# A change to a kernel

A Trainium2 kernel in Tile. Each change is traced through the code before it is run; then its result is given, and at the end why.

## The inputs

From the reference program:

~~~python
D_MODEL = 1024
BATCH = 1
SEQ = 256
DEPTH = 2
NORM_EPS = 1e-6
MASK_VALUE = -1e30
D_FF = 2816
N_BRANCHES = 4
BRANCH_WIDTH = 512
HG_HEADS = 4
HG_KDIM = 128
HG_VDIM = BRANCH_WIDTH // HG_HEADS
HG_CHUNK = 64
S5_GROUP = 16
S5_GROUPS = BRANCH_WIDTH // S5_GROUP
S5_STATE = 64
S5_DT_MIN = 1e-3
S5_DT_MAX = 1e-1
CONV_CH = BRANCH_WIDTH
CONV_WIDTH = 31
ATT_HEAD_DIM = 128
ATT_CONFIGS = ((128, 1), (512, 4), (2048, 16))
ATT_GROUPS = len(ATT_CONFIGS)
ATT_HEADS_PER_GROUP = BRANCH_WIDTH // ATT_HEAD_DIM
ATT_HEADS = ATT_GROUPS * ATT_HEADS_PER_GROUP
ATT_QBLOCK = 128
ROPE_THETA = 500000.0
ROPE_DIM = ATT_HEAD_DIM // 4
IN_SPLITS = (HG_HEADS * HG_KDIM, HG_HEADS * HG_KDIM, HG_HEADS * HG_VDIM, HG_HEADS * HG_VDIM,
             BRANCH_WIDTH, 2 * CONV_CH, 3 * ATT_HEADS * ATT_HEAD_DIM, N_BRANCHES * D_MODEL)
IN_WIDTH = int(sum(IN_SPLITS))
IN_SPLIT_POINTS = tuple(int(v) for v in np.cumsum(IN_SPLITS)[:-1])
kernel_name = 'hybrid_gated_parallel_mixers'
~~~

The reference program's inputs, by name, type and shape:

~~~text
x: float32 [1, 256, 1024]
positions: int32 [1, 256]
ffn1_norm: float32 [2, 1024]
ffn1_w_gate: float32 [2, 1024, 2816]
ffn1_w_up: float32 [2, 1024, 2816]
ffn1_w_down: float32 [2, 2816, 1024]
mix_norm: float32 [2, 1024]
w_in: float32 [2, 1024, 12288]
hg_lb_logits: float32 [2, 512]
hg_gnorm: float32 [2, 512]
s5_a_re: float32 [2, 32, 64]
s5_a_im: float32 [2, 32, 64]
s5_log_dt: float32 [2, 32]
s5_b_re: float32 [2, 32, 64, 16]
s5_b_im: float32 [2, 32, 64, 16]
s5_c_re: float32 [2, 32, 16, 64]
s5_c_im: float32 [2, 32, 16, 64]
s5_d: float32 [2, 512]
s5_w_glu: float32 [2, 512, 1024]
conv_w: float32 [2, 31, 512]
conv_b: float32 [2, 512]
conv_ln_g: float32 [2, 512]
conv_ln_b: float32 [2, 512]
w_branch: float32 [2, 4, 512, 1024]
w_out: float32 [2, 1024, 1024]
ffn2_norm: float32 [2, 1024]
ffn2_w_gate: float32 [2, 1024, 2816]
ffn2_w_up: float32 [2, 1024, 2816]
ffn2_w_down: float32 [2, 2816, 1024]
final_norm: float32 [1024]
~~~

## The kernel

This version passes the check below. Parts that the changes do not touch are left out, as marked.

~~~python
import math
from collections import deque
from contextlib import ExitStack
import numpy as np
import concourse.bass as bass
import concourse.tile as tile
from concourse import mybir
from concourse._compat import with_exitstack
from concourse.masks import make_identity
F32 = mybir.dt.float32
FR = mybir.dt.float32r
I32 = mybir.dt.int32
# ... lines 13 to 15 left out
P = 128
# ... lines 17 to 21 left out
SC = 128.0 ** -0.5
W_COLS = 12288
# ... lines 24 to 39 stand in the diff
            self.loads += loads
            self.slots += [(base + i, view) for i, view in slots]
        self.left = [0] * len(self.loads)
        for i, _ in self.slots:
            self.left[i] += 1
        self.raw = {}
        self.n_load = self.n_split = self.n_taken = self.n_done = 0
        self.ready = deque()
# ... lines 48 to 50 left out
            raw = self.pool.tile([P, 2048], F32, tag="raw", name=f"raw{self.n_load}", bufs=NRAW)
# ... lines 52 to 56 left out
    def pump(self, n=1):
        for _ in range(n):
# ... lines 59 to 62 left out
            src = view(self.raw[i])
            hi = self.pool.tile([P, 1024], FR, tag="whi", name=f"whi{self.n_split}", bufs=NW)
# ... lines 65 to 72 stand in the diff
            if not self.left[i]:
                del self.raw[i]
            self.load()
    def take(self):
        while not self.ready:
# ... lines 78 to 86 left out
def trunk(ctx, tc, x_in, positions, ffn1_norm, ffn1_w_gate, ffn1_w_up, ffn1_w_down, mix_norm, w_in,
          hg_lb_logits, hg_gnorm, s5_a_re, s5_a_im, s5_log_dt, s5_b_re, s5_b_im, s5_c_re, s5_c_im,
# ... lines 89 to 95 stand in the diff
    dr = ctx.enter_context(tc.tile_pool(name="dr", bufs=1, space=bass.MemoryType.DRAM))
    def const(shape, name, dtype=F32):
        return sb.tile(shape, dtype, tag=name, name=name, bufs=1)
    def H(shape, name, dtype=F32):
        return sb.tile(shape, dtype, tag="heap", name=name, bufs=NHEAP)
    def H2(shape, name, dtype=F32):
        return sb.tile(shape, dtype, tag="half", name=name, bufs=NHALF)
    U8 = mybir.dt.uint8
    def acc_bank(name):
        return ps.tile([P, 512], F32, tag="acc", name=name, bufs=4)
    def tr_bank(name):
        return ps.tile([P, 512], F32, tag="tr", name=name, bufs=2)
    def mx_bank(name):
        return ps.tile([P, 512], F32, tag="mx", name=name, bufs=2)
    def tiny(shape, name, bufs=4):
        return sb.tile(shape, F32, tag=name, name=name, bufs=bufs)
    def split(hi, lo, src, eng_hi=None):
        S.activation(hi, src, AF.Copy)
        V.tensor_tensor(lo, src, hi.bitcast(F32), op=ALU.subtract)
    groups = []
    def rows_of(w, r0, n, c0, w_):
        return w[r0:r0 + n, c0:c0 + w_].rearrange("(k p) f -> p k f", p=P)
    def g_tok(w, pieces):
        loads = []
        for i in range(2):
            parts, at = [], 0
# ... lines 122 to 125 left out
        groups.append((loads, [(i, lambda r, j=j: r[:, 2 * j:2 * j + 2, :]) for i in range(2) for j in range(2)]))
# ... lines 127 to 160 left out
    GLU_ORDER = [(i, 4 + i) for i in range(4)]
    BR_ORDER = [(2 * i, 2 * i + 1) for i in range(4)]
# ... lines 163 to 171 stand in the diff
        for what, *arg in ORDER:
            if what in "ig":
                g_tok(w_in[l], [(SIMPLE[what], 512)])
            elif what in SIMPLE:
                g_feat(w_in[l], SIMPLE[what])
            elif what == "att":
                g_tok(w_in[l], att_runs(arg[0]))
            elif what == "gate":
                for half in range(2):
                    g_feat(w_in[l], C_GATE + 1024 * arg[0] + 512 * half)
            elif what == "glu":
                g_rows_feat(s5_w_glu[l], GLU_ORDER)
            else:
                g_rows_feat(w_branch[l, arg[0]], BR_ORDER)
# ... lines 186 to 211 stand in the diff
    for t in range(2):
        nc.scalar.dma_start(x[t], x_in[0, t * P:(t + 1) * P, :])
# ... lines 214 to 216 left out
    gain_src.append(final_norm)
    gains = {}
    def load_gain(n):
        if n < len(gain_src) and n not in gains:
            g = H([P, DM], f"gain{n}")
            src = gain_src[n]
# ... lines 223 to 234 left out
    for key, src in (("lb", hg_lb_logits), ("cb", conv_b), ("lg", conv_ln_g), ("lbn", conv_ln_b)):
# ... lines 236 to 261 left out
        V.tensor_scalar(k, k, MAGIC, None, op0=ALU.add)
        V.tensor_scalar(k, k, MAGIC, None, op0=ALU.subtract)
# ... lines 264 to 268 left out
    def prepare():
        dd = H([P, 3, 256], "dd", I32)
        di = H([P, 3, 256], "di", I32)
        lev = H2([P, 4, P], "lev", I32)
# ... lines 273 to 325 left out
        src = H2([P, 2, 16], "angc")
# ... lines 327 to 346 left out
        V.tensor_scalar(omlbs, omlb, SC, None, op0=ALU.mult)
# ... lines 348 to 354 left out
        are, aim, ldt = s5p[:, 0:32], s5p[:, 32:64], s5p[:, 64:96]
        dt, xr, mag, th, thr = t5("dt"), t5("xr"), t5("mag"), t5("th"), t5("thr")
        S.activation(dt, ldt, AF.Exp)
        V.tensor_tensor(xr, are, dt, op=ALU.mult)
        V.tensor_tensor(th, aim, dt, op=ALU.mult)
# ... lines 360 to 362 left out
        hs, hc, ab = t5("hs"), t5("hc"), t5("ab")
        S.activation(hs, thr, AF.Sin, scale=0.5)
        V.scalar_tensor_tensor(ab, thr, -1.0, thr, op0=ALU.mult, op1=ALU.max)
        S.activation(hc, ab, AF.Sin, bias=halfpi, scale=-0.5)
        cm1, cth, sth = t5("cm1"), t5("cth"), t5("sth")
        V.scalar_tensor_tensor(cm1, hs, -2.0, hs, op0=ALU.mult, op1=ALU.mult)
        V.tensor_scalar(cth, cm1, 1.0, None, op0=ALU.add)
        V.scalar_tensor_tensor(sth, hs, 2.0, hc, op0=ALU.mult, op1=ALU.mult)
        yield
        em, th2, den, msk = t5("em"), t5("th2"), t5("den"), const([P, 32], "s5msk", I32)
        S.activation(th2, xr, AF.Tanh, scale=0.5)
        V.tensor_scalar(den, th2, -1.0, 1.0, op0=ALU.mult, op1=ALU.add)
        V.tensor_scalar(den, den, 0.25, None, op0=ALU.max)
        V.reciprocal(den, den)
        V.scalar_tensor_tensor(th2, th2, 2.0, den, op0=ALU.mult, op1=ALU.mult)
        V.tensor_scalar(em, mag, -1.0, None, op0=ALU.add)
        V.scalar_tensor_tensor(ab, xr, -1.0, xr, op0=ALU.mult, op1=ALU.max)
        V.tensor_scalar(msk, ab, 0.5, None, op0=ALU.is_lt)
# ... lines 381 to 383 left out
        V.tensor_tensor(m1, em, cth, op=ALU.mult)
        V.tensor_tensor(m1, m1, cm1, op=ALU.add)
        V.tensor_tensor(abim, mag, sth, op=ALU.mult)
        V.tensor_tensor(t1, are, are, op=ALU.mult)
        V.tensor_tensor(t2, aim, aim, op=ALU.mult)
        V.tensor_tensor(den, t1, t2, op=ALU.add)
        V.reciprocal(den, den)
        V.tensor_tensor(t1, m1, are, op=ALU.mult)
        V.tensor_tensor(t2, abim, aim, op=ALU.mult)
        V.tensor_tensor(t1, t1, t2, op=ALU.add)
        V.tensor_tensor(zr, t1, den, op=ALU.mult)
        V.tensor_tensor(t1, abim, are, op=ALU.mult)
        V.tensor_tensor(t2, m1, aim, op=ALU.mult)
        V.tensor_tensor(t1, t1, t2, op=ALU.subtract)
        V.tensor_tensor(zi, t1, den, op=ALU.mult)
# ... lines 399 to 414 stand in the diff
        draw = tiny([16, 2, 16], "draw", 1)
        for k, (bs, cs) in enumerate(((s5_b_re, s5_c_re), (s5_b_im, s5_c_im))):
# ... lines 417 to 439 left out
        V.tensor_tensor(r4, mag, mag, op=ALU.mult)
        V.tensor_tensor(r4, r4, r4, op=ALU.mult)
# ... lines 442 to 450 left out
        for half in range(2):
            hs = slice(4 * half, 4 * half + 4)
            bv = [bb[:, k].rearrange("p (a h) c -> p a h c", a=2)[:, :, hs, None, :] for k in range(2)]
            qv = [pq[:, k].rearrange("p i (a h) -> p a h i", a=2)[:, :, hs, :, None] for k in range(2)]
            for k, op in ((0, ALU.subtract), (1, ALU.add)):
                o, u1, u2 = (H2([P, 4, 2, 4, 16], n) for n in ("b4", "u1", "u2"))
                for a in range(2):
                    V.tensor_tensor(u1[:, :, a], bv[k][:, a].to_broadcast([P, 4, 4, 16]),
                                    qv[0][:, a].to_broadcast([P, 4, 4, 16]), op=ALU.mult)
                    V.tensor_tensor(u2[:, :, a], bv[1 - k][:, a].to_broadcast([P, 4, 4, 16]),
                                    qv[1][:, a].to_broadcast([P, 4, 4, 16]), op=ALU.mult)
                V.tensor_tensor(o, u1, u2, op=op)
                yield
                b = mx_bank(f"b4{half}{k}")
# ... lines 465 to 471 stand in the diff
            b = mx_bank(f"s5c{k}")
            for a in range(4):
                for g in range(2):
                    T.matmul(b[64 * g:64 * g + 64, a * P:(a + 1) * P], craw[:, k, a, :], ident, start=True, stop=True)
# ... lines 476 to 479 left out
        for half in range(2):
            hs = slice(8 * half, 8 * half + 8)
            cv = [ct[:, k, hs, None, :].to_broadcast([P, 8, 4, 16]) for k in range(2)]
            qv = [pw[:, k, 1:5, :].rearrange("p i j -> p j i")[:, hs, :, None].to_broadcast([P, 8, 4, 16])
# ... lines 484 to 494 left out
        for quarter in range(4):
            half, h0 = quarter // 2, 4 * (quarter % 2)
            hs = slice(4 * quarter, 4 * quarter + 4)
# ... lines 498 to 529 left out
        for half in range(2):
            hs = slice(8 * half, 8 * half + 8)
# ... lines 532 to 566 left out
        T.matmul(o, ah, bh, start=first, stop=False)
        T.matmul(o, ah, bl, start=False, stop=False)
        T.matmul(o, al, bh, start=False, stop=last)
    def cols_tok(hT, evac, name, outer=False):
        banks = [acc_bank(f"{name}_t{t}") for t in range(2)]
        slots = []
        def part(t, s):
            hi, lo = slots[s]
            for k in range(2):
                kk = 2 * s + k
                hh, hl = hT[0][kk // 4], hT[1][kk // 4]
                tc_ = slice(t * P, (t + 1) * P)
                mm3(banks[t], hh[:, kk % 4, tc_], hl[:, kk % 4, tc_], hi[:, k, :], lo[:, k, :], kk == 0, kk == 7)
        if outer:
            for t in range(2):
                for s in range(4):
                    if t == 0:
                        slots.append(ws.take())
                    part(t, s)
                    if t == 1:
                        ws.done()
                    if s == 1:
                        tick()
                evac(t, banks[t])
                tick()
        else:
            for s in range(4):
                slots.append(ws.take())
                for t in range(2):
                    part(t, s)
                    if s == 3:
                        if t == 1:
                            ws.done()
                        evac(t, banks[t])
                if s < 3:
                    ws.done()
                tick()
    def cols_feat(hT, evac, name, n=512):
        for half in range(n // 256):
# ... lines 606 to 618 left out
    def rows_feat(yT, evac, name, slots=(0, 1, 2, 3)):
# ... lines 620 to 643 left out
        V.scalar_tensor_tensor(xn, x[t], rstd, gains[n], op0=ALU.mult, op1=ALU.mult)
# ... lines 645 to 658 left out
    def ffn(hT, tail):
        gT = ([], [])
        waiting = deque()
        for c, (c0, n) in enumerate(FFC):
# ... lines 663 to 666 left out
            sg = {}
# ... lines 668 to 696 left out
        late = []
# ... lines 698 to 722 left out
    def residual_norm(final=False):
        hT = None if final else new_hT()
# ... lines 725 to 738 left out
    def mixers(l, hT, tail):
        yT = {}
        m = {}
        gnb = H2([P, 512], "gnb")
        gsrc = hg_gnorm[l]
        nc.scalar.dma_start(gnb, bass.AP(tensor=gsrc.tensor, offset=gsrc.offset, ap=[[0, P], [1, 512]]))
# ... lines 745 to 807 stand in the diff
                    T.matmul(b[:, hs], at[:, 2 * h + t, :], v[:, t, hs], start=True, stop=(t == 0))
                    if t:
                        T.matmul(b[:, hs], ax[:, h, :], v[:, 0, hs], start=False, stop=True)
# ... lines 811 to 815 left out
                V.tensor_scalar(ss[:, 0:4], ss[:, 0:4], EPS, None, op0=ALU.add)
                G.tensor_tensor(ss[:, 4:8], ss[:, 0:4], neghalf.to_broadcast([P, 4]), op=ALU.pow)
                yield
                y = H2([P, 512], "ya")
                for h in range(4):
# ... lines 821 to 826 stand in the diff
                    T.transpose(b2[:, i * P:(i + 1) * P], y[:, i * P:(i + 1) * P], ident)
                split(yT[0][0][:, :, t * P:(t + 1) * P], yT[0][1][:, :, t * P:(t + 1) * P],
# ... lines 829 to 834 stand in the diff
            yield
            U = H([P, 16, 64], "U")
            uv = ud.rearrange("(h c) (j a) (i n) -> j i a c h n", c=16, a=2, i=4)
            for jp in range(2):
                for i in range(4):
                    for a in range(2):
                        r = 64 * jp + 16 * i
                        nc.scalar.dma_start(U[r:r + 16, 8 * a:8 * a + 8, :], uv[jp, i, a])
            yield
            yield
# ... lines 845 to 850 stand in the diff
                    for jp in range(2):
                        r = slice(64 * jp, 64 * jp + 64)
                        T.matmul(kb[g][r, 64 * h:64 * h + 64], K4[r, 2 * h + g, :], U[r, 2 * h + g, :],
# ... lines 854 to 872 stand in the diff
                    js = slice(8 * jp + 4 * half, 8 * jp + 4 * half + 4)
                    bv = wb[jp].rearrange("p (h k n) -> p h k n", h=4, k=2)
                    uc, us = H2([P, 4, 2, 64], "uc"), H2([P, 4, 2, 64], "us")
                    V.tensor_tensor(uc, bv, ctab[:, js, None, :].to_broadcast([P, 4, 2, 64]), op=ALU.mult)
# ... lines 877 to 882 stand in the diff
                V.tensor_tensor_scan(w, rt.rearrange("p j n -> p (j n)"), w, 0.0, ALU.mult, ALU.add)
                yield
            X = []
            for k, op in ((0, ALU.subtract), (1, ALU.add)):
                xa, u = H([P, 16, 64], f"X{k}"), H([P, 16, 64], "xu")
                V.tensor_tensor(u, W[0], (ctab, stab)[k], op=ALU.mult)
                yield
                if k == 0:
                    u2 = H([P, 16, 64], "xu2")
                    V.tensor_tensor(u2, W[1], stab, op=ALU.mult)
                    V.tensor_tensor(xa[:, :, 1:64], u[:, :, 0:63], u2[:, :, 0:63], op=op)
                else:
                    V.tensor_tensor(W[1], W[1], ctab, op=ALU.mult)
                    V.tensor_tensor(xa[:, :, 1:64], u[:, :, 0:63], W[1][:, :, 0:63], op=op)
# ... lines 897 to 902 stand in the diff
                    for jp in range(2):
                        for g in range(2):
                            r, o = slice(64 * g, 64 * g + 64), slice(64 * jp, 64 * jp + 64)
                            T.matmul(yb[g][o, 64 * h:64 * h + 64], C4[k][r, 8 * jp + h].rearrange("p i c -> p (i c)"),
                                     X[k][r, 8 * jp + h, :], start=(k == 0), stop=(k == 1))
                if h == 3:
                    yield
# ... lines 910 to 915 stand in the diff
            yield
            yield
            yield
            z = H([P, 2, 8, 64], "s5z")
# ... lines 920 to 928 left out
        def conv():
            z = m["z"]
            a = H([P, 4, 256], "cacc")
            for fb in range(4):
                for back in range(31):
                    src, dst = z[:, fb, 0:256 - back], a[:, fb, back:256]
                    wt = cw[l][:, 30 - back, fb:fb + 1]
                    if back == 0:
                        c = col["cb"] + 4 * l + fb
                        V.tensor_scalar(dst, src, wt, vcol[:, c:c + 1], op0=ALU.mult, op1=ALU.add)
                    else:
                        V.scalar_tensor_tensor(dst, src, wt, dst, op0=ALU.mult, op1=ALU.add)
                    if back % 3 == 2:
                        yield
                yield
            xc = {}
            for t in range(2):
                b = tr_bank(f"cT{t}")
                for fb in range(4):
                    T.transpose(b[:, fb * P:(fb + 1) * P], a[:, fb, t * P:(t + 1) * P], ident)
                st = tiny([P, 6], "bst", 2)
                mv = tiny([P, 4], "bmv", 2)
                V.bn_stats(st, b)
                V.bn_aggr(mv[:, 0:2], st)
                V.tensor_scalar(mv[:, 2:3], mv[:, 1:2], EPS, None, op0=ALU.add)
                G.tensor_tensor(mv[:, 3:4], mv[:, 2:3], neghalf, op=ALU.pow)
                yield
                xc[t] = H2([P, 512], f"xc{t}")
                V.tensor_scalar(xc[t], b, mv[:, 0:1], mv[:, 3:4], op0=ALU.subtract, op1=ALU.mult)
                yield
            yT[2] = pair("yC")
            for half in range(2):
                b = tr_bank(f"cB{half}")
                for i in range(2):
                    fb = 2 * half + i
                    for t in range(2):
                        T.transpose(b[:, i * 256 + t * P:i * 256 + (t + 1) * P], xc[t][:, fb * P:(fb + 1) * P], ident)
                y = H2([P, 2, 256], "yc")
                for i in range(2):
                    fb = 2 * half + i
                    cg = col["lg"] + 4 * l + fb
                    cb_ = col["lbn"] + 4 * l + fb
                    S.activation(y[:, i, :], b[:, i * 256:(i + 1) * 256], AF.Silu, bias=vcol[:, cb_:cb_ + 1],
                                 scale=vcol[:, cg:cg + 1])
                split(yT[2][0][:, 2 * half:2 * half + 2, :], yT[2][1][:, 2 * half:2 * half + 2, :], y)
                yield
        att = {}
        yd = [None, None]
        def rope_turn(raw, pieces, t, name):
            n = len(pieces)
            rv = raw.rearrange("p (h d) -> p h d", d=P)[:, :n]
            xa = rv[:, :, 0:32]
            A = tiny([P, 4, 32], "ropeA", 2)[:, :n]
            B = tiny([P, 4, 32], "ropeB", 2)[:, :n]
# ... lines 983 to 993 stand in the diff
                T.transpose(b[:, i * P:(i + 1) * P], rv[:, i, :], ident)
            i = 0
            while i < n:
                k, h, g = pieces[i]
                j = i + 1
                while j < n and pieces[j][:2] == (k, h):
# ... lines 1000 to 1004 left out
        def ev_att(ci):
            pieces = PIECES[4 * ci:4 * ci + 4]
            def ev(t, bank):
# ... lines 1008 to 1017 left out
                if vs:
                    _, h, g = pieces[vs[0]]
                    S.activation(att[2, h][:, t, g * P:(g + len(vs)) * P], bank[:, vs[0] * P:(vs[-1] + 1) * P], AF.Copy)
            return ev
        def attend(h):
            q, k, v = (att[i, h] for i in range(3))
            if h == 0:
# ... lines 1025 to 1042 stand in the diff
                else:
                    b = mx_bank("as1")
                    for g in range(2):
# ... lines 1046 to 1051 stand in the diff
                    V.tensor_tensor_reduce(sc[:, 2, :], b2[:, 0:256], mk[:, 2, :], SC, NEG, ALU.add, ALU.max,
# ... lines 1053 to 1064 stand in the diff
                        T.matmul(bo[:, 0:P], pT[:, i, :], v[:, kb, g * P:(g + 1) * P],
                                 start=(i0 + i == 0), stop=(i0 + i == len(blocks) - 1))
                for i0 in range(0, len(blocks), 3):
                    part = blocks[i0:i0 + 3]
                    b = tr_bank("pTb")
                    for i, (g, kb) in enumerate(part):
                        T.transpose(b[:, i * P:(i + 1) * P], sc[:, g, kb * P:(kb + 1) * P], ident)
                    pT = H2([P, 3, P], "pT")
                    S.activation(pT, b[:, :384].rearrange("p (a q) -> p a q", a=3), AF.Copy)
# ... lines 1074 to 1079 stand in the diff
            yT[3] = pair("yD")
            for t in range(2):
                b = tr_bank("ydT")
                for i in range(4):
                    T.transpose(b[:, i * P:(i + 1) * P], yd[t][:, i * P:(i + 1) * P], ident)
# ... lines 1085 to 1093 left out
        def ev_u(h, bank):
            if h == 0:
                m["uT"] = H([P, 4, 256], "uT")
            S.activation(m["uT"][:, 2 * h:2 * h + 2, :].rearrange("p k (i n) -> p k n i", i=4),
                         bank.rearrange("p (k n i) -> p k n i", k=2, i=4), AF.Copy)
        def ev_q(h, bank):
            if h == 0:
                m["qT"] = H([P, 4, 256], "qT")
            S.activation(m["qT"][:, 2 * h:2 * h + 2, :], two(bank), AF.Silu)
        def ev_g(t, bank):
# ... lines 1104 to 1110 stand in the diff
        def ev_a(h, bank):
            if h == 0:
                m["z"] = H([P, 4, 256], "cz")
            V.tensor_tensor(m["z"][:, 2 * h:2 * h + 2, :], two(bank), two(m["sb", h]), op=ALU.mult)
        def ev_f(h, bank):
# ... lines 1116 to 1118 left out
            kT, lf = m["kT"], m["lf"]
            hs = slice(2 * h, 2 * h + 2)
# ... lines 1121 to 1131 left out
        ev = {"i": ev_i, "u": ev_u, "q": ev_q, "g": ev_g, "b": ev_b, "a": ev_a, "f": ev_f}
        gens = {}
        def attend_all(h, before):
            while before in side:
                yield
            yield from attend(h)
        merged = mT = None
# ... lines 1139 to 1163 stand in the diff
                    def ev_gt(h, bank):
                        S.activation(gt[half][:, 2 * h:2 * h + 2, :], two(bank), AF.Sigmoid)
                    cols_feat(hT, ev_gt, f"pgt{arg[0]}{half}")
            elif what == "glu":
                finish(gens[1])
# ... lines 1169 to 1174 left out
                    split(yT[1][0][:, i, :], yT[1][1][:, i, :], ym)
                rows_feat(m.pop("zT"), ev_glu, "glu", slots=(0, 2, 1, 3))
# ... lines 1177 to 1183 stand in the diff
                    mT = ([H([P, 4, 256], f"mTh{i}", FR) for i in range(2)],
                          [H([P, 4, 256], f"mTl{i}", FR) for i in range(2)])
                def ev_br(i, bank):
                    cs = slice(2 * (i % 2), 2 * (i % 2) + 2)
                    dst, gv = merged[i // 2][:, cs, :], gt[i // 2][:, cs, :]
                    if first:
# ... lines 1190 to 1197 left out
        for half in range(2):
# ... lines 1199 to 1204 left out
    hT = new_hT()
# ... lines 1206 to 1208 left out
    for l in range(DEPTH):
# ... lines 1210 to 1216 left out
            def f(t, acc, scale):
                if key not in state:
                    state[key] = residual_norm(final=(key == (DEPTH - 1, 2)))
                state[key][1](t, acc, scale)
# ... lines 1221 to 1224 left out
        hT = state[l, 0][0]
        mixers(l, hT, late_tail((l, 1)))
        hT = state[l, 1][0]
        ffn(hT, late_tail((l, 2)))
        hT = state[l, 2][0]
# ... lines 1230 to 1234 left out
def kernel(**inputs):
# ... lines 1236 to 1241 left out
    arrays, args = {}, []
    for name in _INS:
        a = _np.ascontiguousarray(inputs[name])
        arrays[f"in_{name}_dram"] = a
        args.append(nc.dram_tensor(f"in_{name}_dram", a.shape, _mybir.dt.from_np(a.dtype), kind="ExternalInput").ap())
    for i, (shape, dtype) in enumerate(_OUTS):
        dt = _mybir.dt.from_np(_np.dtype(dtype))
        args.append(nc.dram_tensor(f"out_{i}_dram", shape, dt, kind="ExternalOutput").ap())
# ... lines 1250 to 1254 left out
~~~

## The check

Each version is built for the chip and then run in the instruction-level simulator with its race detector on. The run must end, and the outputs must be finite and agree with the reference within bounds. A version can fail by a data race, a semaphore race, a deadlock, NaN or inf, wrong values, a read of memory that it has not written, or a refusal by the build. The simulator fills memory that was never written with NaN and refuses most reads of bytes that still belong to an earlier tile. Tile gives a tile its slot at its first write; tiles of one tag take their slots in the order in which the code first writes them, while other ready work may be reordered; a deadlock over slots is found when the kernel is built.

## Change 1, to the kernel above

~~~diff
--- before.py
+++ after.py
@@ -24,16 +24,42 @@
 C_Q, C_F, C_I, C_G, C_U, C_CA, C_CB, C_ATT, C_GATE = 0, 512, 1024, 1536, 2048, 2560, 3072, 3584, 8192
 NW = 5
 NRAW = 4
-NHEAP = 17
+NHEAP = 24
+LAG = 1.6
 NHALF = 10
 TWO_PI = 2.0 * math.pi
 CW1 = 6.28125
 CW2 = float(np.float32(TWO_PI - CW1) - np.float32(np.fmod(np.float32(TWO_PI - CW1), 2.0 ** -20)))
 CW3 = TWO_PI - CW1 - CW2
 MAGIC = 12582912.0
+class Paced:
+    def __init__(self, engine, cost):
+        self.engine, self.cost, self.at = engine, cost, 0.0
+    def __getattr__(self, name):
+        f = getattr(self.engine, name)
+        if name == "dma_start":
+            return f
+        def call(*args, **kw):
+            self.at += self.cost(name, args)
+            return f(*args, **kw)
+        return call
+def size(ap):
+    return math.prod(ap.shape[1:])
+def dve_cost(name, args):
+    n = size(args[0])
+    if name == "tensor_copy" or name == "tensor_scalar" and n > 64:
+        return 0.08 + n / 1600
+    return 0.1 + n / 960
+def act_cost(name, args):
+    return 0.1 + size(args[0]) / 1150
+def pe_cost(name, args):
+    if name == "transpose":
+        return 0.11
+    n = size(args[2])
+    return max(0.107, n / 2370 * (1 if args[2].dtype == FR else 4))
 class Stream:
-    def __init__(self, nc, pool, groups):
-        self.nc, self.pool = nc, pool
+    def __init__(self, nc, pool, groups, act, dve):
+        self.nc, self.pool, self.act, self.dve = nc, pool, act, dve
         self.loads, self.slots = [], []
         for loads, slots in groups:
             base = len(self.loads)
@@ -65,8 +91,8 @@
             lo = self.pool.tile([P, 1024], FR, tag="wlo", name=f"wlo{self.n_split}", bufs=NW)
             k = src.shape[1]
             hv, lv = (w.rearrange("p (k f) -> p k f", k=k) for w in (hi, lo))
-            self.nc.scalar.activation(hv, src, AF.Copy)
-            self.nc.vector.tensor_tensor(lv, src, hv.bitcast(F32), op=ALU.subtract)
+            self.act.activation(hv, src, AF.Copy)
+            self.dve.tensor_tensor(lv, src, hv.bitcast(F32), op=ALU.subtract)
             self.ready.append((hv, lv))
             self.n_split += 1
             self.left[i] -= 1
@@ -89,7 +115,7 @@
           s5_d, s5_w_glu, conv_w, conv_b, conv_ln_g, conv_ln_b, w_branch, w_out, ffn2_norm,
           ffn2_w_gate, ffn2_w_up, ffn2_w_down, final_norm, out, dbg=None):
     nc = tc.nc
-    V, S, G, T = nc.vector, nc.scalar, nc.gpsimd, nc.tensor
+    V, S, T, G = Paced(nc.vector, dve_cost), Paced(nc.scalar, act_cost), Paced(nc.tensor, pe_cost), nc.gpsimd
     ctx.enter_context(tc.manual_schedule())
     sb = ctx.enter_context(tc.tile_pool(name="sb", bufs=1))
     ps = ctx.enter_context(tc.tile_pool(name="ps", bufs=1, space=bass.MemoryType.PSUM))
@@ -163,9 +189,9 @@
     PIECES = [(k, h, g) for h in range(4) for k in range(3) for g in range(3)]
     def att_runs(i):
         return [(C_ATT + 1536 * k + 512 * g + P * h, P) for k, h, g in PIECES[4 * i:4 * i + 4]]
-    ORDER = [("i",), ("u",), ("b",), ("a",), ("q",), ("f",), ("g",)] + [("att", i) for i in range(5)] + \
-        [("gate", 2), ("branch", 2)] + [("att", i) for i in range(5, 9)] + \
-        [("gate", 0), ("branch", 0), ("gate", 1), ("glu",), ("branch", 1), ("gate", 3), ("branch", 3)]
+    ORDER = [("u",), ("f",), ("q",), ("i",), ("g",)] + [("att", i) for i in range(9)] + [("b",), ("a",)] + \
+        [("gate", 0), ("branch", 0), ("gate", 1), ("glu",), ("branch", 1), ("gate", 3), ("branch", 3),
+         ("gate", 2), ("branch", 2)]
     SIMPLE = {"i": C_I, "u": C_U, "b": C_CB, "a": C_CA, "q": C_Q, "f": C_F, "g": C_G}
     for l in range(DEPTH):
         g_ffn(ffn1_w_gate[l], ffn1_w_up[l], ffn1_w_down[l])
@@ -186,26 +212,44 @@
         for half in range(2):
             g_tok(w_out[l], [(512 * half, 512)])
         g_ffn(ffn2_w_gate[l], ffn2_w_up[l], ffn2_w_down[l])
-    ws = Stream(nc, sb, groups)
+    ws = Stream(nc, sb, groups, S, V)
     side = []
-    def start(gen):
-        side.append(gen)
-        return gen
-    def step_side():
-        for g in list(side):
-            try:
-                next(g)
-            except StopIteration:
-                side.remove(g)
-    def finish(gen):
-        while gen in side:
-            try:
-                next(gen)
-            except StopIteration:
-                side.remove(gen)
+    def start(gen, late=0, fill=False):
+        job = [late, gen, fill, 0]
+        side.append(job)
+        side.sort(key=lambda j: j[0])
+        return job
+    def step(job):
+        try:
+            job[3] = next(job[1]) or 0
+        except StopIteration:
+            side.remove(job)
+            return False
+        return True
+    def room():
+        return V.at - T.at < LAG and S.at - T.at < LAG
+    def finish(job):
+        while job in side:
+            for j in list(side):
+                step(j)
+    free = [2]
+    def grab(n=1):
+        while free[0] < n:
+            yield
+        free[0] -= n
+    def drop(n=1):
+        free[0] += n
     def tick():
         ws.pump()
-        step_side()
+        V.at, S.at = max(V.at, T.at), max(S.at, T.at)
+        for job in list(side):
+            if not room():
+                return
+            if job[3] > 0:
+                job[3] -= 1
+            elif step(job) and job[2]:
+                while room() and step(job):
+                    pass
     ident = const([P, P], "ident")
     make_identity(nc, ident)
     x = [const([P, DM], f"x{t}") for t in range(2)]
@@ -399,16 +443,16 @@
         V.tensor_tensor(diag, ident[:, 0:64], ident[:, 64:128], op=ALU.add)
         V.tensor_reduce(mi, diag.rearrange("p (i c) -> p i c", i=4), axis=AX.X, op=ALU.add)
         s5v.update(mag=mag, cth=cth, sth=sth, zr=zr, zi=zi)
-    ctab = const([P, 16, 64], "ctab")
-    stab = const([P, 16, 64], "stab")
-    B4 = const([P, 8, 2, P], "B4")
-    C4 = [const([P, 16, 4, 16], f"C4{k}") for k in range(2)]
-    K4 = const([P, 16, 64], "K4")
+    tab = {}
     r4 = const([P, 16], "r4")
     mi = const([P, 4], "mi")
     diag = const([P, 64], "diag")
     def s5_tables(l):
         js = slice(16 * l, 16 * (l + 1))
+        ctab, stab, K4 = (H([P, 16, 64], n) for n in ("ctab", "stab", "K4"))
+        B4 = [H([P, 4, 2, P], f"B4{k}") for k in range(2)]
+        C4 = [H([P, 16, 4, 16], f"C4{k}") for k in range(2)]
+        tab[l] = ctab, stab, B4, C4, K4
         mag, cth, sth, zr, zi = (s5v[k][:, js] for k in ("mag", "cth", "sth", "zr", "zi"))
         braw = H2([P, 2, 16, 16], "braw")
         craw = H2([P, 2, 4, 64], "craw")
@@ -465,7 +509,7 @@
                 ov = o.rearrange("p h a i c -> p h (a i c)")
                 for h in range(4):
                     T.transpose(b[:, h * P:(h + 1) * P], ov[:, h], ident)
-                S.activation(B4[:, hs, k, :], b.rearrange("p (h s) -> p h s", h=4), AF.Copy)
+                S.activation(B4[half][:, :, k, :], b.rearrange("p (h s) -> p h s", h=4), AF.Copy)
                 yield
         ct = H2([P, 2, 16, 16], "ct")
         for k in range(2):
@@ -745,63 +789,82 @@
         def pair(name):
             return H([P, 4, 256], name + "h", FR), H([P, 4, 256], name + "l", FR)
         def hgrn():
-            v, sgn = m["v"], m["sg"]
             qT, kT, Pm = m["qT"], m["kT"], m["lf"]
             K = H([P, 4, 256], "KL")
             S.activation(K, kT, AF.Copy)
             at = H([P, 8, P], "att")
+            def halves(a, mm):
+                return a.rearrange("p h t -> p (h t)").rearrange("p (n s m) -> p n s m", s=2, m=mm)
+            ERs, ELs = {}, {}
+            def decays(lev):
+                mm = 1 << lev
+                nb = 1024 // (2 * mm)
+                Pv = halves(Pm, mm)
+                ERs[lev] = ER = H2([P, nb, mm], "ER")
+                S.activation(ER, Pv[:, :, 1, :], AF.Exp)
+                tot = Pv[:, :, 0, mm - 1:mm].to_broadcast([P, nb, mm])
+                if lev > 0:
+                    ELs[lev] = EL = H2([P, nb, mm], "EL")
+                    V.tensor_tensor(EL, tot, Pv[:, :, 0, :], op=ALU.subtract)
+                    S.activation(EL, EL, AF.Exp)
+                if lev < 7:
+                    V.tensor_tensor(Pv[:, :, 1, :], Pv[:, :, 1, :], tot, op=ALU.add)
+            def factors(lev):
+                kv, qv, Kv = (halves(a, 1 << lev) for a in (kT, qT, K))
+                V.tensor_tensor(ERs[lev], ERs[lev], qv[:, :, 1, :], op=ALU.mult)
+                if lev > 0:
+                    V.tensor_tensor(Kv[:, :, 0, :], ELs.pop(lev), kv[:, :, 0, :], op=ALU.mult)
             yield
             for half in range(2):
+                yield from grab()
                 b = mx_bank(f"hd{half}")
                 for p4 in range(4):
                     p8 = 4 * half + p4
                     h, blk = p8 // 2, p8 % 2
                     T.matmul(b[:, p4 * P:(p4 + 1) * P], kT[:, h, blk * P:(blk + 1) * P],
                              qT[:, h, blk * P:(blk + 1) * P], start=True, stop=True)
+                if half == 0:
+                    decays(0)
+                else:
+                    factors(0)
+                yield
                 V.tensor_tensor(at[:, 4 * half:4 * half + 4, :], b.rearrange("p (a t) -> p a t", a=4),
                                 ident[:, None, :].to_broadcast([P, 4, P]), op=ALU.mult)
-                yield
-            def halves(a, mm):
-                return a.rearrange("p h t -> p (h t)").rearrange("p (n s m) -> p n s m", s=2, m=mm)
+                drop()
             for lev in range(8):
                 mm = 1 << lev
-                nb = 1024 // (2 * mm)
-                Pv, kv, qv, Kv = (halves(a, mm) for a in (Pm, kT, qT, K))
-                ER = H2([P, nb, mm], "ER")
-                S.activation(ER, Pv[:, :, 1, :], AF.Exp)
-                tot = Pv[:, :, 0, mm - 1:mm].to_broadcast([P, nb, mm])
-                if lev > 0:
-                    EL = H2([P, nb, mm], "EL")
-                    V.tensor_tensor(EL, tot, Pv[:, :, 0, :], op=ALU.subtract)
-                    S.activation(EL, EL, AF.Exp)
-                if lev < 7:
-                    V.tensor_tensor(Pv[:, :, 1, :], Pv[:, :, 1, :], tot, op=ALU.add)
-                yield
-                V.tensor_tensor(ER, ER, qv[:, :, 1, :], op=ALU.mult)
-                if lev > 0:
-                    V.tensor_tensor(Kv[:, :, 0, :], EL, kv[:, :, 0, :], op=ALU.mult)
-                yield
+                yield from grab()
                 b = mx_bank(f"hl{lev}")
-                ERf = ER.rearrange("p n m -> p (n m)")
+                ERf = ERs.pop(lev).rearrange("p n m -> p (n m)")
                 if lev < 7:
                     for p8 in range(8):
                         h, blk = p8 // 2, p8 % 2
                         T.matmul(b[:, p8 * 64:(p8 + 1) * 64], K[:, h, blk * P:(blk + 1) * P],
                                  ERf[:, p8 * 64:(p8 + 1) * 64], start=True, stop=True)
+                    decays(lev + 1)
+                else:
+                    for h in range(4):
+                        T.matmul(b[:, h * P:(h + 1) * P], K[:, h, 0:P], ERf[:, h * P:(h + 1) * P],
+                                 start=True, stop=True)
+                yield
+                if lev < 7:
                     ng = 64 // mm
                     bv = b.rearrange("p (a g m) -> p a g m", a=8, g=ng)
                     av = at.rearrange("p a (g s m) -> p a g s m", s=2, m=mm)[:, :, :, 1, :]
                     mv = hmask[:, lev, :].rearrange("p (g m) -> p g m", m=mm)[:, None].to_broadcast([P, 8, ng, mm])
                     V.copy_predicated(av, mv, bv)
+                    factors(lev + 1)
                 else:
-                    for h in range(4):
-                        T.matmul(b[:, h * P:(h + 1) * P], K[:, h, 0:P], ERf[:, h * P:(h + 1) * P],
-                                 start=True, stop=True)
                     ax = H2([P, 4, P], "attx")
                     S.activation(ax, b.rearrange("p (h t) -> p h t", h=4), AF.Copy)
-                yield
+                drop()
+                yield
+            while "sg" not in m:
+                yield
+            v, sgn = m.pop("v"), m.pop("sg")
             yT[0] = pair("yA")
             for t in range(2):
+                yield from grab()
                 b = mx_bank(f"ho{t}")
                 for h in range(4):
                     hs = slice(h * P, (h + 1) * P)
@@ -821,6 +884,7 @@
                     hs = slice(h * P, (h + 1) * P)
                     V.scalar_tensor_tensor(y[:, hs], b[:, hs], ss[:, 4 + h:5 + h], sgn[:, t, hs], op0=ALU.mult,
                                            op1=ALU.mult)
+                drop()
                 yield
                 b2 = tr_bank(f"yaT{t}")
                 for i in range(4):
@@ -829,6 +893,7 @@
                       b2.rearrange("p (k f) -> p k f", k=4))
                 yield
         def s5():
+            ctab, stab, B4, C4, K4 = tab.pop(l)
             ud = dr.tile([P, 4, 256], F32, tag=f"ud{l}", name=f"ud{l}", bufs=1)
             nc.scalar.dma_start(ud, m.pop("uT"))
             yield
@@ -845,6 +910,7 @@
             yield
             yk = H([P, 16, 64], "yk")
             ykv = yk.rearrange("p (h g) n -> p g h n", g=2)
+            yield from grab(2)
             kb = [mx_bank(f"yk{g}") for g in range(2)]
             for h in range(8):
                 for g in range(2):
@@ -854,19 +920,21 @@
                                  start=True, stop=True)
             for g in range(2):
                 S.activation(ykv[:, g], kb[g].rearrange("p (h n) -> p h n", h=8), AF.Copy)
+            drop(2)
             yield
             rt = H([P, 16, 64], "rt")
             S.activation(rt, r4[:, :, None].to_broadcast([P, 16, 64]), AF.Copy)
             G.memset(rt[:, :, 0:1], 0.0)
             W = [H([P, 16, 64], f"W{k}") for k in range(2)]
             for half in range(2):
+                yield from grab(2)
                 wb = [mx_bank(f"w{half}{jp}") for jp in range(2)]
                 for h in range(4):
                     for k in range(2):
                         for jp in range(2):
                             for g in range(2):
                                 r, o = slice(64 * jp, 64 * jp + 64), slice(64 * g, 64 * g + 64)
-                                T.matmul(wb[jp][o, 128 * h + 64 * k:128 * h + 64 * k + 64], B4[r, 4 * half + h, k, o],
+                                T.matmul(wb[jp][o, 128 * h + 64 * k:128 * h + 64 * k + 64], B4[half][r, h, k, o],
                                          U[r, 8 * half + 2 * h + g, :], start=True, stop=True)
                 yield
                 for jp in range(2):
@@ -877,6 +945,7 @@
                     V.tensor_tensor(us, bv, stab[:, js, None, :].to_broadcast([P, 4, 2, 64]), op=ALU.mult)
                     V.tensor_tensor(W[0][:, js], uc[:, :, 0], us[:, :, 1], op=ALU.add)
                     V.tensor_tensor(W[1][:, js], uc[:, :, 1], us[:, :, 0], op=ALU.subtract)
+                    drop()
                     yield
             for k in range(2):
                 w = W[k].rearrange("p j n -> p (j n)")
@@ -897,6 +966,7 @@
                 G.memset(xa[:, :, 0:1], 0.0)
                 X.append(xa)
                 yield
+            yield from grab(2)
             yb = [mx_bank(f"y{g}") for g in range(2)]
             for h in range(8):
                 for k in range(2):
@@ -910,6 +980,7 @@
             yield
             for g in range(2):
                 V.tensor_tensor(ykv[:, g], yb[g].rearrange("p (h n) -> p h n", h=8), ykv[:, g], op=ALU.add)
+            drop(2)
             S.activation(yk, yk, AF.Gelu_apprx_tanh)
             zd = dr.tile([P, 16, 64], F32, tag=f"zd{l}", name=f"zd{l}", bufs=1)
             nc.scalar.dma_start(zd, yk)
@@ -983,11 +1054,10 @@
             cb = cosd[:, t, None, :].to_broadcast([P, n, 32])
             s1 = sind[:, t, None, 0:16].to_broadcast([P, n, 16])
             s2 = sind[:, t, None, 16:32].to_broadcast([P, n, 16])
-            G.tensor_tensor(A, xa, cb, op=ALU.mult)
-            G.tensor_tensor(B[:, :, 0:16], rv[:, :, 16:32], s1, op=ALU.mult)
-            G.tensor_tensor(B[:, :, 16:32], rv[:, :, 0:16], s2, op=ALU.mult)
-            G.tensor_tensor(xa, A, B, op=ALU.add)
-            yield
+            V.tensor_tensor(A, xa, cb, op=ALU.mult)
+            V.tensor_tensor(B[:, :, 0:16], rv[:, :, 16:32], s1, op=ALU.mult)
+            V.tensor_tensor(B[:, :, 16:32], rv[:, :, 0:16], s2, op=ALU.mult)
+            V.tensor_tensor(xa, A, B, op=ALU.add)
             yield
             b = tr_bank(name)
             for i in range(n):
@@ -1025,18 +1095,18 @@
                 for t in range(2):
                     yd[t] = H2([P, 512], f"yd{t}")
             yield
-            yield
-            yield
             for qb in range(2):
                 n = 256 if qb else P
                 sc = H([P, 3, n], "scores")
                 mk = amask[:, :, P - qb * P:]
                 mx = tiny([P, 4], "amx")
                 qs = slice(qb * P, (qb + 1) * P)
+                yield from grab(1 + qb)
                 if qb == 0:
                     b = mx_bank("as0")
                     for g in range(3):
                         T.matmul(b[:, g * P:(g + 1) * P], q[:, g, qs], k[:, g, 0:P], start=True, stop=True)
+                    yield
                     V.tensor_tensor_reduce(sc, b[:, :384].rearrange("p (g k) -> p g k", g=3), mk, SC, NEG, ALU.add, ALU.max,
                                            accum_out=mx[:, 0:1])
                     V.tensor_scalar(mx[:, 2:3], mx[:, 0:1], -1.0, None, op0=ALU.mult)
@@ -1046,6 +1116,7 @@
                         T.matmul(b[:, g * 256:(g + 1) * 256], q[:, g, qs], k[:, g, :], start=True, stop=True)
                     b2 = mx_bank("as2")
                     T.matmul(b2[:, 0:256], q[:, 2, qs], k[:, 2, :], start=True, stop=True)
+                    yield
                     V.tensor_tensor_reduce(sc[:, 0:2, :].rearrange("p g k -> p (g k)"), b,
                                            mk[:, 0:2, :].rearrange("p g k -> p (g k)"), SC, NEG, ALU.add, ALU.max,
                                            accum_out=mx[:, 0:1])
@@ -1053,12 +1124,14 @@
                                            accum_out=mx[:, 1:2])
                     V.tensor_tensor(mx[:, 2:3], mx[:, 0:1], mx[:, 1:2], op=ALU.max)
                     V.tensor_scalar(mx[:, 2:3], mx[:, 2:3], -1.0, None, op0=ALU.mult)
+                drop(1 + qb)
                 yield
                 sm = tiny([P, 2], "asm")
                 S.activation(sc, sc, AF.Exp, bias=mx[:, 2:3], accum_out=sm[:, 0:1])
                 V.reciprocal(sm[:, 1:2], sm[:, 0:1])
                 yield
                 blocks = [(g, kb) for g in range(3) for kb in range(qb + 1)]
+                yield from grab()
                 bo = mx_bank("apv")
                 def pv(i0, part, pT):
                     for i, (g, kb) in enumerate(part):
@@ -1074,6 +1147,7 @@
                     yield
                     pv(i0, part, pT)
                 V.tensor_scalar(yd[qb][:, h * P:(h + 1) * P], bo[:, 0:P], sm[:, 1:2], None, op0=ALU.mult)
+                drop()
                 yield
             if h < 3:
                 return
@@ -1104,7 +1178,7 @@
             if t == 0:
                 m["sg"] = H([P, 2, 512], "hsg")
             S.activation(m["sg"][:, t, :], bank, AF.Silu)
-            G.tensor_tensor(m["sg"][:, t, :], m["sg"][:, t, :], gnb, op=ALU.mult)
+            V.tensor_tensor(m["sg"][:, t, :], m["sg"][:, t, :], gnb, op=ALU.mult)
         def ev_b(h, bank):
             m["sb", h] = H2([P, 512], f"cvb{h}")
             S.activation(m["sb", h], bank, AF.Sigmoid)
@@ -1139,25 +1213,21 @@
         gt = None
         for what, *arg in ORDER:
             if what in "ig":
-                cols_tok(hT, ev[what], "p" + what, outer=(what == "i"))
-                if what == "g":
-                    gens[0] = start(hgrn())
+                cols_tok(hT, ev[what], "p" + what)
             elif what in SIMPLE:
                 cols_feat(hT, ev[what], "p" + what)
                 if what == "u":
                     gens[1] = start(s5())
+                elif what == "q":
+                    gens[0] = start(hgrn(), 1)
                 elif what == "a":
-                    gens[2] = start(conv())
+                    gens[2] = start(conv(), 3, True)
             elif what == "att":
                 ci = arg[0]
-                if ci == 0:
-                    finish(gens[1])
-                    finish(gens[2])
-                    finish(gens[0])
                 cols_tok(hT, ev_att(ci), f"att{ci}")
                 for h in range(4):
                     if (9 * h + 8) // 4 == ci:
-                        gens[3] = start(attend_all(h, gens.get(3)))
+                        gens[3] = start(attend_all(h, gens.get(3)), 2)
             elif what == "gate":
                 gt = [H([P, 4, 256], f"gate{arg[0]}_{i}") for i in range(2)]
                 for half in range(2):
@@ -1177,7 +1247,7 @@
             else:
                 b = arg[0]
                 finish(gens[b])
-                first, last = merged is None, b == 3
+                first, last = merged is None, b == 2
                 if first:
                     merged = [H([P, 4, 256], f"mrg{i}") for i in range(2)]
                 if last:
~~~

### Trace

1. The diff, hunk by hunk.
- `NHEAP` 17 to 24: tag "heap" gains 7 slots. `LAG`, `Paced` and the cost functions are Python bookkeeping.
- `Stream` issues the hi/lo split through the wrappers; tags "raw", "whi", "wlo" keep their sizes.
- `V, S, T` are wrapped; `G` stays `nc.gpsimd`.
- `ORDER` becomes u, f, q, i, g, att 0 to 8, b, a, then branches 0, 1, 3, 2.
- `start`, `step`, `finish`, `tick` are rewritten; `grab` and `drop` count the 2 "mx" banks.
- `ctab`, `stab`, `K4`, `B4`, `C4` move from const tags to 7 "heap" tiles held in `tab[l]`; `B4` becomes two [P, 4, 2, P] tiles.
- `hgrn` is pipelined, starts after "q", and waits on `"sg" not in m`.
- `s5` and `attend` get grabs and drops; RoPE and `ev_g` move from GpSimd to VectorE.
- The main loop loses the three `finish` calls at att 0; `last` becomes `b == 2`.

2. SBUF space. Each table holds 1024 fp32, 4096 bytes per partition. Removed: `ctab`, `stab`, `K4` at 4096 each, `B4` at 8192, two `C4` at 4096, total 28672 bytes. Added: 7 slots × 4096 = 28672 bytes. The net change is zero.

3. `B4` indices. The old read `B4[r, 4 * half + h, k, o]` becomes `B4[half][r, h, k, o]`. The write to `B4[half][:, :, k, :]` covers the old `hs` = 4·half to 4·half+4. Both values of k are written per half, so every element read has a writer.

4. Wrappers and new operands. `pe_cost` takes `args[2]`, the moving operand in every printed matmul. The RoPE operands and `ev_g`'s `m["sg"]` and `gnb` were legal on GpSimd, which cannot reach PSUM, so they lie in SBUF on all 128 partitions. VectorE takes them with both inputs starting in quadrant 0.

5. When does `hgrn` first read v and sg? Ticks: `cols_tok` gives 4 per chunk. `tick` steps a job at most once unless `fill` is set, which only `conv` has. `hgrn` starts after "q". Its yields before the wait: 1 initial, 2 for the halves, 2 per level × 8, total 19. Only 8 ticks (i and g) pass before `ev_g(1)` is traced, in the last trip of "g". The `finish` calls inside "i" and "g", if any, are not printed. So `m.pop("sg")` comes after both halves of `m["sg"]` and `m["v"]` are written.

6. The `hgrn` pipeline by hand.
- Half 0: matmuls into hd0, then `decays(0)`: ER0 = exp of the odd halves of `Pm`, then `Pm` is updated.
- Half 1: `factors(0)` multiplies ER0 by q.
- Level 0: matmuls read `K` and ER0; `decays(1)` reads `Pm` after the level-0 update, as in the old order; after the yield come `copy_predicated` and `factors(1)`, which overwrites `Kv[:, :, 0, :]`.
- That write is traced after the level-0 matmuls that read `K`, so Tile holds it behind them.
- Level 6 calls `decays(7)` and `factors(7)`; level 7 pops ER7 and writes `ax`.
`ERs.pop(lev)` happens after `factors(lev)`, and `ELs.pop(lev)` once per level above 0. The values match the old sequence.

7. The "mx" count. `hgrn`: grab 1, drop 1 for hd, hl and ho. `s5`: 2/2 for `kb`, 2 then 1+1 for `wb`, 2/2 for `yb`. `attend`: `1 + qb` both ways, 1/1 for apv. Each `drop` follows the last printed reader of its bank, for example the `tensor_scalar` that reads `bo`. No job grabs while holding, so the Python loop cannot lock. One question remains. With `s5` holding w01 after the first `drop()`, another job takes a bank; does it get the freed w00 slot? It does, whether slots rotate or come from a free list. A long-held bank such as apv or ho beside two quick allocations by another job is different: under strict rotation the second would land on the held slot. This stays open.

8. `s5_tables` uses `mx_bank` with no grab. Its call site is left out, as is the line that sets `tab[l]` running before `tab.pop(l)`. If that site still tests a generator against `side`, which now holds lists, the table work could still be in flight; the lines are not printed.

9. The "tr" tag has 2 slots and no counter. Tiles held across a yield: `conv`'s cT over one yield, `attend`'s pTb is read before its yield. `conv` now runs after att 8, beside `attend(3)` and the gates. cT is held while `attend` allocates pTb once per step and RoPE jobs are done. If `room()` stops `conv` with cT open while `attend`, sorted earlier, steps twice, two pTb tiles pass through the other slot; this works with a free list and blocks under rotation.

10. The "half" tag, 10 slots, unchanged, with more tenants at once.
- Long-lived: `gnb` until g, `yd0`, `yd1` from `attend(0)` at att 2 until `attend(3)`, `ax` through the ho stage.
- `hgrn` peak: ER and EL of the next level plus the current ER, 3.
- `s5`: `uc`, `us`, 2. `attend`: `pT`. `ev_att` staging is left out.
During att 2 to 5 that is 2 + 3 + 2 + 1 plus staging, about 8 to 10. Many of these are released inside their step, so the count is near the limit without clearly passing it.

11. The "heap" tag, 24 slots. The old code finished `s5`, `conv` and `hgrn` before att 0; now they overlap attention. Live set around att 1 to 2:
- `hT`: 4. Tables: up to 7 (`K4`, `B4` leave early).
- `hgrn`: `qT`, `kT`, `lf`, `K`, `at`, `v`, `sg`: 7.
- `s5`: at the W stage `U`, `yk`, `rt`, two `W` with 6 tables, 11; at the X stage `yk`, two `W`, `xa`, `u`, `u2` with 4 tables, 10.
- attention: q, k, v tiles, 3 per head, plus `scores`; next gain, if it is loaded by then.
`s5` starts after u and has about 16 ticks of f, q, i, g before att 0; it reaches the X stage at about step 14 and needs roughly 27 steps, fewer ticks being useful when `room()` fails or a grab waits. At att 0 to 2: 4 + 7 + 10 + 3 + gain = 25, and 28 once head 1 tiles open while head 0 is live. This exceeds 24 if `s5` and `hgrn` are both still in those stages. `s5` has first priority in `tick`, which shortens the overlap, and the exact pacing depends on unprinted tick counts. Under `manual_schedule` a tile with no free slot is in a cycle if the release it waits on is traced later on the same queues, behind its own first write.

12. Weighing. Space, indices, operands and the order of values close. The open faults are slot shortages: "heap" at an estimated 25 or more against 24 is the strongest, then "half", then rotation on "mx" and "tr". All end the same way, as a slot deadlock found at build. The estimate is not exact, so a pass remains possible; the forecast is a deadlock.

Verdict before the run: it deadlocks (chance of passing: 33 in 100).

### Result

The version passed the check.

## Why change 1 passed

A near version deadlocked:

~~~text
DeadlockException: Deadlock detected!
Tile hl1_3559 (needed by I-3560, InstMatmult from kernel.py::44) is waiting for a slot of tag 'mx' of pool 'ps' (bufs=2); all of that tag's slots are held by y0_3489, y1_3490.
Tile raw56_3695 (needed by I-3696, InstDMACopy from kernel.py::80) is waiting for a slot of tag 'raw' of pool 'sb' (bufs=4); all of that tag's slots are held by raw52_3351, raw53_3395, raw54_3444, raw55_3484.
If the tiles on a line above must be live at the same time, raise bufs= for their tag or give some of them another tag.
  line 1284, in kernel: with _tile.TileContext(nc) as tc:
~~~

From that version to this one (the hunks that bear on the fault; 15 others are left out):

~~~diff
--- before.py
+++ after.py
@@ -231,5 +231,13 @@
     def finish(job):
         while job in side:
-            step(job)
+            for j in list(side):
+                step(j)
+    free = [2]
+    def grab(n=1):
+        while free[0] < n:
+            yield
+        free[0] -= n
+    def drop(n=1):
+        free[0] += n
     def tick():
         ws.pump()
@@ -794,29 +824,17 @@
                     T.matmul(b[:, p4 * P:(p4 + 1) * P], kT[:, h, blk * P:(blk + 1) * P],
                              qT[:, h, blk * P:(blk + 1) * P], start=True, stop=True)
+                if half == 0:
+                    decays(0)
+                else:
+                    factors(0)
+                yield
                 V.tensor_tensor(at[:, 4 * half:4 * half + 4, :], b.rearrange("p (a t) -> p a t", a=4),
                                 ident[:, None, :].to_broadcast([P, 4, P]), op=ALU.mult)
-                yield
-            def halves(a, mm):
-                return a.rearrange("p h t -> p (h t)").rearrange("p (n s m) -> p n s m", s=2, m=mm)
+                drop()
             for lev in range(8):
                 mm = 1 << lev
-                nb = 1024 // (2 * mm)
-                Pv, kv, qv, Kv = (halves(a, mm) for a in (Pm, kT, qT, K))
-                ER = H2([P, nb, mm], "ER")
-                S.activation(ER, Pv[:, :, 1, :], AF.Exp)
-                tot = Pv[:, :, 0, mm - 1:mm].to_broadcast([P, nb, mm])
-                if lev > 0:
-                    EL = H2([P, nb, mm], "EL")
-                    V.tensor_tensor(EL, tot, Pv[:, :, 0, :], op=ALU.subtract)
-                    S.activation(EL, EL, AF.Exp)
-                if lev < 7:
-                    V.tensor_tensor(Pv[:, :, 1, :], Pv[:, :, 1, :], tot, op=ALU.add)
-                yield
-                V.tensor_tensor(ER, ER, qv[:, :, 1, :], op=ALU.mult)
-                if lev > 0:
-                    V.tensor_tensor(Kv[:, :, 0, :], EL, kv[:, :, 0, :], op=ALU.mult)
-                yield
+                yield from grab()
                 b = mx_bank(f"hl{lev}")
-                ERf = ER.rearrange("p n m -> p (n m)")
+                ERf = ERs.pop(lev).rearrange("p n m -> p (n m)")
                 if lev < 7:
                     for p8 in range(8):
@@ -829,10 +854,9 @@
                     mv = hmask[:, lev, :].rearrange("p (g m) -> p g m", m=mm)[:, None].to_broadcast([P, 8, ng, mm])
                     V.copy_predicated(av, mv, bv)
+                    factors(lev + 1)
                 else:
-                    for h in range(4):
-                        T.matmul(b[:, h * P:(h + 1) * P], K[:, h, 0:P], ERf[:, h * P:(h + 1) * P],
-                                 start=True, stop=True)
                     ax = H2([P, 4, P], "attx")
                     S.activation(ax, b.rearrange("p (h t) -> p h t", h=4), AF.Copy)
+                drop()
                 yield
             while "sg" not in m:
@@ -937,4 +967,5 @@
                 X.append(xa)
                 yield
+            yield from grab(2)
             yb = [mx_bank(f"y{g}") for g in range(2)]
             for h in range(8):
@@ -950,4 +981,5 @@
             for g in range(2):
                 V.tensor_tensor(ykv[:, g], yb[g].rearrange("p (h n) -> p h n", h=8), ykv[:, g], op=ALU.add)
+            drop(2)
             S.activation(yk, yk, AF.Gelu_apprx_tanh)
             zd = dr.tile([P, 16, 64], F32, tag=f"zd{l}", name=f"zd{l}", bufs=1)
~~~

The tightest place is tag "mx", with `bufs=2`. In the old kernel `hgrn` started after "g", and `finish(gens[1])` at att 0 ran `s5` out before `hgrn` took a step. The change removes that call and starts `hgrn` after "q".

`s5` holds both `yb` banks across `if h == 3: yield` and the next `yield`. In the near version `hgrn` stepped in that gap, and the message names it: hl1_3559 waits for 'mx', held by y0_3489 and y1_3490. Those banks free only after the add into `ykv[:, g]`. That add, and likely the `yb` matmuls for h = 4 to 7, are traced after hl1's matmul and its `copy_predicated`, on the same TensorE and VectorE queues. The raw56_3695 line is likely the weight stream stalled behind that cycle. It was found at build, so no program resulted.

The rule comes from the message: a tile waits while all slots of its tag are held. The code meets it: `yield from grab(2)` before `yb` sets `free[0]` to 0, so `yield from grab()` before `mx_bank(f"hl{lev}")` only yields until `drop(2)`, which follows the add. `finish` now steps every job, so a waiting `grab` cannot spin alone. No chip run is shown.

The trace in hindsight. Step 11 went wrong with "At att 0 to 2: 4 + 7 + 10 + 3 + gain = 25". It added peaks without checking that they coincide. Its own numbers put the X stage at about step 14 with about 16 ticks before att 0; the printed yields give steps 14 to 17. A tile takes its slot at first write, and `PIECES[0:4]` holds only q and k of head 0. So att 0 gives 4 + 7 + 10 + 2 = 23. Head 1 opens at piece 9, in att 2. At the `yb` stage `s5` holds about 5 heap tiles. Step 10 added peaks in the same way: `uc` and `us` live in steps 7 to 11 of `s5`, which step 11's tick count puts before att 0, and `yd0` and `yd1` take their slots at their first writes inside `attend(0)`, which starts only after att 2. Step 12 built its forecast of a deadlock on these sums.

Step 7 found the `grab`/`drop` pairs, then left them open on a possible rotation of slots, a worry that step 9 repeated for "tr"; the message speaks only of all slots being held. Step 5's 8 printed ticks before `ev_g(1)` are 7, which changes nothing.

To carry over. When a change interleaves generators that share a pool tag, check that every tile held across a `yield` is covered by a counter or a spare slot. Count the live tiles at one trace point from first write to last use, read or write, and do not add peaks from different stages.
